# A change to a kernel

A Trainium2 kernel in raw Bass. Each change is traced through the code before it is run; then its result is given, and at the end why.

## The inputs

From the reference program:

~~~python
D_MODEL = 1024
BATCH = 1
SEQ = 256
DEPTH = 1
GRID_W = 64
CTX_LEN = 256
NH_M = 4
DQK_M = D_MODEL // 8
DV_M = D_MODEL // 4
MLSTM_CHUNK = 128
NH_D = 8
DH_D = D_MODEL // 16
Q_BLOCK = 128
ROPE_BASE = 10000.0
N_EXPERTS = 32
TOP_K = 4
D_FF = D_MODEL
SWIGLU_LIMIT = 7.0
SWIGLU_ALPHA = 1.702
EXPERT_BLOCK = 128
NORM_EPS = 1e-6
SPLIT_SIZES = (NH_M * DQK_M, NH_M * DQK_M, NH_M * DV_M, 4 * NH_M, NH_M * DV_M,
               NH_D * 2 * DH_D, NH_D * 2 * DH_D, NH_D * 2 * DH_D, D_MODEL, D_MODEL)
IN_COLS = sum(SPLIT_SIZES)
DEPTH_2 = 2
N_META = 16
BLOCK = 128
PAD = BLOCK - N_META
D_RNN = D_MODEL
LRU_BLOCKS = 8
LRU_BS = D_RNN // LRU_BLOCKS
LRU_C = 8.0
CONV_A = 4
N_Q_HEADS = 16
N_KV_HEADS = 2
HEAD_DIM = 64
Q_PER_KV = N_Q_HEADS // N_KV_HEADS
WINDOW = 128
Q_DIM = N_Q_HEADS * HEAD_DIM
KV_DIM = N_KV_HEADS * HEAD_DIM
EVEN_IN = 2 * D_RNN + Q_DIM + 2 * KV_DIM
EVEN_MIX = D_RNN + Q_DIM
D_SSM = 2 * D_MODEL
SSD_HEADDIM = 64
SSD_HEADS = D_SSM // SSD_HEADDIM
def setup_inputs(seed=0):
    out = dict(first_inputs(seed))
    for name, value in second_inputs(seed + 1).items():
        if name != "x":
            out[name + "_2"] = value
    return out
def setup_inputs(seed=0):
    import zlib
    import numpy as np
    out = dict(_drawn_inputs(seed))
    spreads = {}
    factors = {'mlstm_norm_g': 15.088,
     'diff_norm_g': 9.536,
     'router_b': 3.156,
     'exp_b1': 8.0,
     'exp_b2': 37.553,
     'l0_lru_b_a_2': 40.372,
     'l0_lru_b_x_2': 8.0,
     'l0_ffn_conv_b_2': 5.439,
     'l1_ssm_conv_b_2': 7.747,
     'l1_ffn_conv_b_2': 8.0,
     'norm2_g': 2.673}
    for name, (base, spread) in spreads.items():
        noise = np.random.default_rng([zlib.crc32(name.encode()), seed]).standard_normal(out[name].shape)
        drawn = base * np.exp(spread * noise) if base else spread * noise
        out[name] = jnp.asarray(drawn.astype(out[name].dtype))
    for name, factor in factors.items():
        out[name] = (out[name] * factor).astype(out[name].dtype)
    return out
~~~

## The kernel

This version passes the check below. Parts that the changes do not touch are left out, as marked.

~~~python
import math
from contextlib import ExitStack
import concourse.bass as bass
from concourse import mybir
import numpy as np
F32 = mybir.dt.float32
I32 = mybir.dt.int32
U32 = mybir.dt.uint32
ALU = mybir.AluOpType
ACT = mybir.ActivationFunctionType
AX_X = mybir.AxisListType.X
P = 128
D = 1024
KT = D // P
T = 256
TT = T // P
EPS = 1e-6
NH_M, DV_M = 4, 256
NH_D, DH_D = 8, 64
LAM_INIT = 0.8 - 0.6 * math.exp(-0.3 * 0)
GRID_W, ROPE_BASE = 64, 10000.0
NE, TOPK, FF = 32, 4, 1024
# ... lines 23 to 28 stand in the diff
SLOPES = [2.0 ** (-8.0 * (i + 1) / HEADS2) for i in range(HEADS2)]
FF2 = 2816
FT = FF2 // P
DS = 2 * D
# ... lines 33 to 37 left out
SEG = [0, 272, 416]
STRIP = 432
R = 6
UW = 2048
NL = 2
def layout(items):
    at, out = 0, {}
    for name, n in items:
        out[name] = (at, n)
        at += n
# ... lines 48 to 54 stand in the diff
    ("d_skip", ST), ("gnorm", ST), ("f1_pre", 8), ("f1_post", 8), ("f1_cw", 3 * 44), ("f1_cb", 44)])
CONST, NCONST = layout([
    ("ident", P), ("ones", P), ("before", P), ("perm", P), ("mask", 2 * 512), ("cos", T), ("sin", T),
    ("slot", SLOTS), ("iota", NE), ("slope", HEADS2), ("pen", 3 * L), ("causal", STRIP), ("eps", 1)])
PEN_OFF = -1.0e30
def constants():
    out = np.zeros((P, NCONST), np.float32)
    def put(name, value):
        at, n = CONST[name]
        out[:, at:at + n] = np.asarray(value, np.float32).reshape(-1, n)
# ... lines 65 to 77 left out
    row, col = t[0] // GRID_W, t[0] % GRID_W
# ... lines 79 to 103 left out
def columns(a):
    a = np.asarray(a, np.float32).reshape(-1, P)
    return a.T
def pack_params(i):
    out = np.zeros((P, NPARAM), np.float32)
    def put(name, value):
        at, n = PARAM[name]
        out[:, at:at + n] = np.asarray(value).reshape(-1, n)
    both = np.stack([i["c"][0], i["c_ctx"]])
    put("c", both.reshape(2, KT, P).transpose(2, 1, 0))
    put("ada_b", columns(i["ada_b"]))
    put("norm1_g", columns(i["norm1_g"]))
    put("norm2_g", columns(i["norm2_g"]))
    put("final_g", columns(i["final_norm_g"]))
    put("mnorm_g", columns(i["mlstm_norm_g"]))
    put("dnorm_g", columns(i["diff_norm_g"]))
    lam = np.zeros((P, 4), np.float32)
    lam[:DH_D] = i["diff_lambda"][0].T
# ... lines 122 to 129 stand in the diff
    put("lru_cb", columns(i["l0_lru_conv_b_2"]))
    put("lru_ba", columns(i["l0_lru_b_a_2"]))
    put("lru_bx", columns(i["l0_lru_b_x_2"]))
    put("lru_lam", columns(i["l0_lru_lambda_2"]))
    put("sinks", i["l0_attn_sinks_2"].reshape(2, 8).T)
    for n in (0, 1):
        put(f"f{n}_pre", columns(i[f"l{n}_ffn_pre_norm_2"]))
        put(f"f{n}_post", columns(i[f"l{n}_ffn_post_norm_2"]))
        put(f"f{n}_cw", columns(i[f"l{n}_ffn_conv_w_2"]).reshape(P, 3, 2, FT).transpose(0, 1, 3, 2))
# ... lines 139 to 160 left out
def lay_out(i):
# ... lines 162 to 170 left out
    out = {
        "xT": tokens(i["x"][0]), "ctxT": tokens(i["ctx"][0]), "metaT": tokens(i["meta_tokens_2"]),
        "params": pack_params(i), "consts": constants(),
        "w_ada": units(i["ada_w"][0]),
        "w_proj": np.concatenate([units(a) for a in (q, k, v, o, dq, dk, dv)]),
        "w_gates": gates.reshape(KT, P, 16).transpose(1, 0, 2),
# ... lines 177 to 184 stand in the diff
        "w_l1": units(w1[:, :3 * DS]),
        "w_dt": w1[:, 3 * DS:].reshape(KT, P, SH).transpose(1, 0, 2),
        "w_l1o": deep_units(i["l1_w_out_2"], 1),
    }
# ... lines 189 to 196 left out
class Chain:
    def __init__(self, eng, sem):
        self.eng, self.sem, self.n = eng, sem, 0
    def __call__(self, ins):
        ins.then_inc(self.sem, 1)
        self.n += 1
        self.eng.wait_ge(self.sem, self.n)
class LoopChain:
    def __init__(self, eng, sem, i, per):
        self.eng, self.sem, self.i, self.per, self.n = eng, sem, i, per, 0
    def __call__(self, ins):
        ins.then_inc(self.sem, 1)
        self.n += 1
        self.eng.wait_ge(self.sem, self.i * self.per + self.n)
    def end(self):
        assert self.n == self.per, self.n
class Count:
    def __init__(self):
        self.unit = self.tile = self.out = self.norm = 0
def program(nc, dram, out):
    with ExitStack() as ctx:
# ... lines 218 to 220 left out
        def sem(name):
            if name not in sems:
                sems[name] = ctx.enter_context(nc.semaphore(name))
            return sems[name]
        ring = sb("ring", [P, R, UW])
        par = sb("par", [P, NPARAM])
# ... lines 227 to 231 left out
        bank = ctx.enter_context(nc.psum_tensor("bank", [P, 8, 512], F32))
# ... lines 233 to 235 left out
        def take(*shape, at=None):
            n = int(np.prod(shape))
            a = Place.at if at is None else at
            if at is None:
                Place.at += n
            Place.top = max(Place.top, a + n)
            assert a + n <= ARENA, (a + n, ARENA)
            v = arena[:, a:a + n]
            if len(shape) == 2:
                v = v.rearrange("p (a b) -> p a b", a=shape[0])
            if len(shape) == 3:
                v = v.rearrange("p (a b c) -> p a b c", a=shape[0], b=shape[1])
            return v
# ... lines 249 to 254 left out
        ident, ones = cst("ident"), cst("ones")
# ... lines 256 to 258 left out
        MOE0 = len(stream)
        EU = 12
# ... lines 261 to 279 left out
                eng.wait_ge(sem("unit_used"), at.unit)
# ... lines 281 to 320 left out
                    mm.then_inc(sem("unit_used"), 1)
                    at.unit += 1
        NB_NORM = 5
        def norm_squares(act, src, dst, tiles=KT):
# ... lines 325 to 387 left out
        PA = take(2, 4, 512, at=work)
# ... lines 389 to 394 left out
        Place.at = 0
        u2T = take(KT, T)
        u2tok = take(TT, D)
        sq2 = take(KT, T)
# ... lines 399 to 422 stand in the diff
        Place.at = 0
        ub = take(KT, L)
        sqb = take(KT, L)
# ... lines 426 to 479 left out
        def _(sp):
            def fill(n, src, width):
                if n >= R:
                    sp.wait_ge(sem("unit_used"), n - R + 1)
                sp.dma_start(ring[:, n % R, 0:width], src).then_inc(sem(f"filled{n % R}"), 16)
            for n, (src, width) in enumerate(stream):
                fill(n, src, width)
            def fill_experts(i, e, filled, used, u0, used0):
# ... lines 488 to 494 stand in the diff
                fill_experts(e, e, "filled", "unit_used", MOE0, MOE0)
            sp.wait_ge(sem("most_known"), 1)
            most = sp.value_load(most_i[0:1, 0:1], min_val=0, max_val=T)
            sp.wait_ge(sem("unit_used"), TAIL0)
            with sp.If(most > SLOTS):
                sp.nop().then_inc(sem("more_used"), R)
# ... lines 501 to 511 left out
        def _(act):
            at = Count()
            chain = Chain(act, sem("act_chain"))
            act.dma_start(par[:, :], dram["params"]).then_inc(sem("par_loaded"), 16)
            act.dma_start(xT, dram["xT"]).then_inc(sem("x_loaded"), 16)
            act.dma_start(ctxT[:, :, :], dram["ctxT"]).then_inc(sem("x_loaded"), 16)
            act.dma_start(con[:, :], dram["consts"]).then_inc(sem("con_loaded"), 16)
            act.dma_start(wg[:, :, :], dram["w_gates"]).then_inc(sem("con_loaded"), 16)
            act.dma_start(wr[:, :, :], dram["w_router"]).then_inc(sem("con_loaded"), 16)
            act.dma_start(wdt[:, :, :], dram["w_dt"]).then_inc(sem("con_loaded"), 16)
            act.dma_start(hT[:, :, 0:META], dram["metaT"]).then_inc(sem("con_loaded"), 16)
# ... lines 523 to 537 left out
            def copy_tiles(n_units, dst, width, func=ACT.Copy, done=None, scale=1.0):
                for n in range(2 * n_units):
                    o, free = tile_out(act, at, n % 2 == 1)
                    act.activation(dst(n), o[:, 0:width], func, scale=scale).then_inc(free, 1)
            def copy_tokens(n_units, dst):
                for n in range(n_units):
                    for t in range(4):
                        o, free = tile_out(act, at, t == 3)
                        act.activation(dst[:, t, n * 256:(n + 1) * 256], o[:, 0:256], ACT.Copy).then_inc(free, 1)
# ... lines 547 to 555 left out
            act.activation(gt1[:, :, :], gt1[:, :, :], ACT.Exp, scale=-1.0).then_inc(sem("gate_exp"), 1)
            act.wait_ge(sem("gates_turned"), 1)
            for d in range(2):
                for kind in range(2):
                    ins = act.activation(grow[0:4, d, kind, :], bank[0:4, 2 * d + kind, :], ACT.Copy)
            ins.then_inc(sem("grow_ready"), 1)
            act.wait_ge(sem("acol_turned"), 1)
            act.activation(acol[:, :, :, :], bank[:, 4, 0:32].rearrange("p (a b c) -> p a b c", a=2, b=4),
                           ACT.Copy).then_inc(sem("acol_ready"), 1)
            def decay(i):
# ... lines 566 to 569 left out
                act.activation(emt[:, i % 2, :], bank[:, 2 + i % 2, T:2 * T], ACT.Exp).then_inc(sem("decay_ready"), 1)
# ... lines 571 to 579 left out
            act.activation(rs8[:, 0:4, :], bank[:, 0:2, :].rearrange("p a (b c) -> p (a b) c", c=T), ACT.Sqrt,
                           bias=cst("eps"), scale=1.0 / DV_M).then_inc(sem("a_root"), 1)
            phase(act, 2)
            act.wait_ge(sem("lam_sums"), 1)
            act.activation(lamc[:, 2:4], bank[:, 4, 0:2], ACT.Exp).then_inc(sem("lam_exp"), 1)
            for h in range(NH_D):
# ... lines 586 to 588 left out
                for j in range(4):
                    ins = act.activation(PA[:, h % 2, j, :], bank[:, j, :], ACT.Exp, bias=nm[:, h % 2, j:j + 1],
                                         scale=DH_D ** -0.5, accum_out=den[:, h % 2, j:j + 1])
                ins.then_inc(sem("probs"), 1)
# ... lines 593 to 600 left out
                act.activation(bout[:, h, :], bank[:, 6 + h % 2, 0:T], ACT.Copy).then_inc(sem("bout_ready"), 1)
# ... lines 602 to 605 left out
            act.activation(rs8[:, :, :], bank[:, 0:4, :].rearrange("p a (b c) -> p (a b) c", c=T), ACT.Sqrt,
                           bias=cst("eps"), scale=1.0 / (2 * DH_D)).then_inc(sem("b_root"), 1)
            phase(act, 4)
            for p in range(4):
                for branch in range(2):
                    for c in range(2):
                        o, free = tile_out(act, at, c == 1)
                        act.activation(sg[:, c, :], o[:, 0:T], ACT.Sigmoid).then_inc(free, 1)
# ... lines 614 to 620 left out
            for k in range(KT):
                act.wait_ge(sem("u2_scaled"), k + 1)
                act.activation(u2T[:, k, :], u2T[:, k, :], ACT.Identity, bias=mod[:, 24 + k, 0:1])\
                   .then_inc(sem("u2_ready"), 1)
            for t in range(TT):
                for b in range(2):
                    act.wait_ge(sem("u2_turned"), 2 * t + b + 1)
                    act.activation(u2tok[:, t, b * 512:(b + 1) * 512], bank[:, 2 * t + b, :], ACT.Copy)\
# ... lines 629 to 666 stand in the diff
            act.wait_ge(sem("x2_ready"), 1)
            norm_squares(act, lambda k: xT[:, k, :], lambda k: sq2[:, k, :])
            norm_root(act, at, rs2, T, D)
            phase(act, 9)
            at.unit = TAIL0
            def pre_norm():
                norm_squares(act, lambda k: hT[:, k, :], lambda k: sqb[:, k, :])
                norm_root(act, at, rsb, L, D)
            def result_tiles(parts):
                for k in range(KT):
# ... lines 677 to 680 left out
                    act.activation(ym[:, k, :], o[:, 0:L], ACT.Copy).then_inc(free, 1)
                norm_root(act, at, rsb, L, D)
            def ffn():
                pre_norm()
                for j in range(FT):
                    if j >= 2:
                        act.wait_ge(sem("ffn_conv"), at.ffn + j - 1)
                    for c in range(2):
                        o, free = tile_out(act, at, c == 1)
                        act.activation(up[:, j % 2, c, 2:], o[:, 0:L], ACT.Copy).then_inc(free, 1)
# ... lines 691 to 698 left out
            act.dma_start(wlru[:, :, :, :], dram["w_lru"]).then_inc(sem("lru_loaded"), 16)
            pre_norm()
            chain(act.activation(lru1[:, :], prm("lru_lam", 0, 8), ACT.Abs))
            act.activation(lru1[:, :], lru1[:, :], ACT.Exp, scale=-1.0).then_inc(sem("lam_exps"), 1)
# ... lines 703 to 705 left out
            for n in range(8):
                o, free = tile_out(act, at, n % 2 == 1)
                act.activation(xr[:, n, 3:], o[:, 0:L], ACT.Copy).then_inc(free, 1)
            for n in range(8):
                o, free = tile_out(act, at, n % 2 == 1)
                act.activation(q0[:, n, :], o[:, 0:L], ACT.Copy).then_inc(free, 1)
            o, free = tile_out(act, at, False)
            act.activation(k0, o[:, 0:L], ACT.Copy).then_inc(free, 1)
            o, free = tile_out(act, at, True)
            act.activation(v0[:, 0:2, :], o[:, 0:2 * P].rearrange("p (a b) -> p a b", a=2), ACT.Copy)
            act.activation(v0[0:META, 2, :], o[0:META, 2 * P:3 * P], ACT.Copy).then_inc(free, 1)
# ... lines 717 to 724 left out
            for n in range(8):
                act.activation(th[:, n, :], rg[:, n, :], ACT.Tanh, scale=lru2[:, n:n + 1]).then_inc(sem("lru_tanh"), 1)
            act.wait_ge(sem("lru_tanh"), 8)
            for n in range(8):
                act.activation(rg[:, n, :], rg[:, n, :], ACT.Exp, scale=nlru[:, n:n + 1]).then_inc(sem("lru_decay"), 1)
# ... lines 730 to 742 left out
            for i in range(HEADS2):
                act.wait_ge(sem("swa_negmax"), i + 1)
                b = i % 2
                for t, (t0, n) in enumerate(TOK):
                    act.activation(sc[0:n, b, t, 0:t0 + n], sc[0:n, b, t, 0:t0 + n], ACT.Exp, bias=snm[0:n, b, t:t + 1],
                                   scale=HD ** -0.5, accum_out=sden[0:n, b, t:t + 1])
# ... lines 749 to 814 left out
        def _(dve):
# ... lines 816 to 823 left out
            chain(dve.tensor_scalar(dg[:, :], prm("dnorm_g", 0, 8), 1.0 - LAM_INIT, None, ALU.mult))
# ... lines 825 to 835 left out
            for t in range(4):
                ins = dve.tensor_tensor(gtok[:, t, :], bank[:, 4, t * 16:(t + 1) * 16], prm("gate_b", 0, 16), ALU.add)
# ... lines 838 to 868 left out
            def decay_args(i):
                h, d = i // 2, i % 2
                dve.wait_ge(sem("m_rows"), i + 1)
                for c in range(4):
                    ins = dve.tensor_scalar(E2[:, i % 2, c, :], bank[:, 2 + i % 2, 0:T], acol[:, d, c, h:h + 1], 0.0,
                                            ALU.add, ALU.min)
                ins.then_inc(sem("arg_ready"), 1)
            def weights(i):
# ... lines 877 to 881 left out
                for b in range(2):
                    ins = dve.scalar_tensor_tensor(
# ... lines 884 to 886 left out
            def divide(i):
# ... lines 888 to 891 left out
                for j in range(2):
                    dst = aout[:, 2 * h + j, :] if d == 0 else tmp[:, j, :]
                    ins = dve.tensor_tensor(dst, bank[:, 4, j * T:(j + 1) * T], dinv, ALU.mult)
# ... lines 895 to 922 left out
            for j in range(2):
                ins = dve.tensor_tensor(lamc[:, j:j + 1], prm("lam_p", 2 * j), prm("lam_p", 2 * j + 1), ALU.mult)
            ins.then_inc(sem("lam_prod"), 1)
# ... lines 926 to 929 left out
            for h in range(NH_D):
                dve.wait_ge(sem("scores"), h + 1)
                for j in range(4):
                    ins = dve.reduce_max(mx[:, j:j + 1], bank[:, j, :], AX_X)
# ... lines 934 to 938 left out
                for qt in range(2):
                    chain(dve.tensor_scalar(PA[:, h % 2, qt, :], PA[:, h % 2, qt, :], rden[:, qt:qt + 1], None, ALU.mult))
                    dve.scalar_tensor_tensor(out=PA[:, h % 2, qt, :], in0=PA[:, h % 2, 2 + qt, :],
                                             scalar=rden[:, 2 + qt:3 + qt], in1=PA[:, h % 2, qt, :],
                                             op0=ALU.mult, op1=ALU.add).then_inc(sem("a_ready"), 1)
# ... lines 944 to 946 left out
            for k in range(KT):
                ins = dve.scalar_tensor_tensor(out=bout[:, k, :], in0=bout[:, k, :], scalar=dg[:, k:k + 1],
# ... lines 949 to 965 left out
            for k in range(8):
                o, free = tile_out(dve, at, k % 2 == 1)
                dve.scalar_tensor_tensor(out=xT[:, k, :], in0=o[:, 0:T], scalar=mod[:, 16 + k, 0:1], in1=xT[:, k, :],
                                         op0=ALU.mult, op1=ALU.add).then_inc(free, 1)
# ... lines 970 to 975 left out
            for t in range(TT):
                chain(dve.tensor_tensor(lg[:, t, :], bank[:, 4, t * NE:(t + 1) * NE], prm("router_b", 0, NE), ALU.add))
                chain(dve.max(top[:, t, :], lg[:, t, :]))
                chain(dve.max_index(topi[:, t, :], top[:, t, :], lg[:, t, :]))
                chain(dve.tensor_copy(topf[:, t, :], topi[:, t, :]))
                dve.tensor_scalar(ntop[:, t:t + 1], top[:, t, 0:1], -1.0, None, ALU.mult).then_inc(sem("top_negated"), 1)
                chain(dve.tensor_scalar(chosen[:, t, :], cst("iota"), topf[:, t, 0:1], None, ALU.is_equal))
                for j in range(1, TOPK):
                    ins = dve.scalar_tensor_tensor(out=chosen[:, t, :], in0=cst("iota"), scalar=topf[:, t, j:j + 1],
                                                   in1=chosen[:, t, :], op0=ALU.is_equal, op1=ALU.add)
# ... lines 986 to 1053 stand in the diff
            for k in range(KT):
                ins = dve.scalar_tensor_tensor(out=xT[:, k, :], in0=yacc[:, k, :], scalar=mod[:, 40 + k, 0:1],
                                               in1=xT[:, k, :], op0=ALU.mult, op1=ALU.add)
            ins.then_inc(sem("x2_ready"), 1)
# ... lines 1058 to 1073 left out
            def conv(dst, src, w, b, taps, last):
                chain(dve.tensor_scalar(dst, src[:, 0:L], w(0), b, ALU.mult, ALU.add))
                for k in range(1, taps):
                    ins = dve.scalar_tensor_tensor(out=dst, in0=src[:, k:k + L], scalar=w(k), in1=dst,
# ... lines 1078 to 1080 left out
                    else:
                        ins.then_inc(last, 1)
# ... lines 1083 to 1137 left out
            def swa_probs(i):
# ... lines 1139 to 1142 left out
                for t, (t0, n) in enumerate(TOK):
                    ins = dve.tensor_scalar(sc[0:n, b, t, 0:t0 + n], sc[0:n, b, t, 0:t0 + n], ssk[0:n, b, t:t + 1],
# ... lines 1145 to 1194 left out
            def ssm_args(h):
# ... lines 1196 to 1203 left out
                for c, (t0, n) in enumerate(TOK):
                    ins = dve.tensor_scalar(dec[0:n, h % 2, SEG[c]:SEG[c] + L - t0],
                                            bank[0:n, 2 + h % 2, SEG[c]:SEG[c] + L - t0],
                                            csc[0:n, c, h:h + 1], 0.0, ALU.add, ALU.min)
                ins.then_inc(sem("ssm_args"), 1)
            def ssm_weights(h):
# ... lines 1210 to 1213 left out
                for c, (t0, n) in enumerate(TOK):
                    seg = slice(SEG[c], SEG[c] + L - t0)
                    ins = dve.scalar_tensor_tensor(out=wts[0:n, h % 2, seg], in0=dec[0:n, h % 2, seg],
                                                   scalar=dtc[0:n, c, h:h + 1], in1=cbm[0:n, (h // 4) % 2, seg],
                                                   op0=ALU.mult, op1=ALU.mult)
                ins.then_inc(sem("ssm_weights"), 1)
# ... lines 1220 to 1247 left out
            at.unit += 2 * KT
            at.out += KT
            post_norm("f1_post")
            phase(dve, 20)
            for n in range(21, LAST_PHASE + 1):
                phase(dve, n)
        @block.gpsimd
# ... lines 1255 to 1261 stand in the diff
                phase(pool, n)
        @block.tensor
        def _(pe):
            at = Count()
# ... lines 1266 to 1294 left out
            mm.then_inc(sem("gates_turned"), 1)
# ... lines 1296 to 1403 left out
            pe.wait_ge(sem("norm_root"), 2)
            pe.matmul(bank[:, 5, 0:NE], cst("before"), chosen[:, 0, :], start=True, stop=True)
            pe.matmul(bank[:, 5, NE:2 * NE], cst("before"), chosen[:, 1, :], start=True, stop=False)
            pe.matmul(bank[:, 5, NE:2 * NE], ones, chosen[:, 0, :], start=False, stop=True)
# ... lines 1408 to 1470 stand in the diff
            at.unit = TAIL0
            norm_sums(pe, at, lambda k: sq2[:, k, :], T)
            phase(pe, 9)
# ... lines 1474 to 1501 left out
            mm.then_inc(sem("unit_used"), 1)
# ... lines 1503 to 1588 left out
            for h in range(SH):
# ... lines 1590 to 1595 left out
                for c, (t0, m) in enumerate(TOK):
                    mm = pe.matmul(bank[s:s + 64, 4 + n % 2, t0:L], xt[0:m, c, h * HD:(h + 1) * HD],
                                   wts[0:m, h % 2, SEG[c]:SEG[c] + L - t0], start=(c == 0), stop=(c == 2),
                                   skip_group_check=True)
# ... lines 1600 to 1622 left out
        chain(dve.scalar_tensor_tensor(out=q, in0=q, scalar=1.0 / n, in1=e, op0=ALU.add, op1=ALU.mult))
    chain(dve.scalar_tensor_tensor(out=q, in0=q, scalar=1.0, in1=s, op0=ALU.add, op1=ALU.mult))
    chain(dve.tensor_scalar(e, q, 2.0, None, ALU.mult))
def kernel(**inputs):
# ... lines 1627 to 1630 left out
    dram = {name: nc.dram_tensor(f"in_{name}", a.shape, F32, kind="ExternalInput").ap()
# ... lines 1632 to 1637 left out
~~~

## The check

Each version is built for the chip and then run in the instruction-level simulator with its race detector on. The run must end, and the outputs must be finite and agree with the reference within bounds. A version can fail by a data race, a semaphore race, a deadlock, NaN or inf, wrong values, a read of memory that it has not written, or a refusal by the build. The simulator fills memory that was never written with NaN and refuses most reads of bytes that still belong to an earlier tile.

## Change 1, to the kernel above

~~~diff
--- before.py
+++ after.py
@@ -23,6 +23,17 @@
 SLOTS = 96
 PASSES = -(-T // SLOTS)
 LIMIT, ALPHA = 7.0, 1.702
+GROUP = 32
+ROUNDS = [[(0, 0), (0, 1), (0, 2), (1, 0)], [(2, 0), (2, 1), (1, 1), (1, 2)], [(3, 0), (3, 1), (3, 2), (2, 2)]]
+def pieces(tasks):
+    out = []
+    for j, (b, g) in enumerate(tasks):
+        if out and out[-1][1] == b and out[-1][2] + out[-1][3] == g:
+            q, b0, g0, n = out.pop()
+            out.append((q, b0, g0, n + 1))
+        else:
+            out.append((j, b, g, 1))
+    return out
 META = 16
 L = META + T
 HEADS2, HD = 16, 64
@@ -48,7 +59,7 @@
     return out, at
 PARAM, NPARAM = layout([
     ("c", 2 * KT), ("ada_b", 48), ("norm1_g", 8), ("norm2_g", 8), ("final_g", 8), ("mnorm_g", 8),
-    ("dnorm_g", 8), ("lam_p", 4), ("gate_b", 16), ("router_b", NE), ("b1", NE * 16), ("b2", NE * 8),
+    ("dnorm_g", 8), ("lam_p", 4), ("gate_b", 16), ("router_b", NE), ("b1", NE * 16),
     ("l0_pre", 8), ("l0_post", 8), ("lru_cw", 32), ("lru_cb", 8), ("lru_ba", 8), ("lru_bx", 8),
     ("lru_lam", 8), ("sinks", HEADS2), ("f0_pre", 8), ("f0_post", 8), ("f0_cw", 3 * 44), ("f0_cb", 44),
     ("l1_pre", 8), ("l1_post", 8), ("ssm_cw", 4 * CT), ("ssm_cb", CT), ("dt_bias", 1), ("a_log", 1),
@@ -122,8 +133,7 @@
     put("lam_p", lam)
     put("gate_b", i["mlstm_gate_b"])
     put("router_b", i["router_b"])
-    put("b1", columns(i["exp_b1"]).reshape(P, NE, 2, 8).transpose(0, 1, 3, 2))
-    put("b2", columns(i["exp_b2"]))
+    put("b1", columns(i["exp_b1"]).reshape(P, NE, 2, 4, 2).transpose(0, 1, 3, 2, 4))
     put("l0_pre", columns(i["l0_mix_pre_norm_2"]))
     put("l0_post", columns(i["l0_mix_post_norm_2"]))
     put("lru_cw", columns(i["l0_lru_conv_w_2"]))
@@ -177,8 +187,9 @@
         "w_merge": np.stack(merge, axis=1).reshape(16, P, -1),
         "w_out": units(i["w_out"][0]),
         "w_router": i["router_w"][0].reshape(KT, P, NE).transpose(1, 0, 2),
-        "w_e1": i["exp_w1"][0].reshape(NE, KT, P, 2, 8, P).transpose(0, 4, 2, 1, 3, 5).reshape(NE, 8, P, -1),
-        "w_e2": i["exp_w2"][0].reshape(NE, KT, P, 4, 256).transpose(0, 3, 2, 1, 4).reshape(NE, 4, P, -1),
+        "w_e1": i["exp_w1"][0].reshape(NE, KT, P, 2, 4, 2 * P).transpose(0, 1, 2, 4, 3, 5).reshape(NE, KT, P, -1),
+        "w_e2": i["exp_w2"][0].reshape(NE, 4, 2, P, D).transpose(0, 1, 3, 2, 4).reshape(NE, 4, P, -1),
+        "b2rows": i["exp_b2"][0],
         "w_l0": units(w0),
         "w_lru": np.stack([i["l0_lru_w_a_2"], i["l0_lru_w_x_2"]]).transpose(2, 0, 1, 3),
         "w_l0o": deep_units(wo0, 1),
@@ -399,24 +410,25 @@
         yacc = take(KT, T)
         rs2 = take(T)
         xe = take(KT, SLOTS)
+        ht = take(3, 512)
+        hg = take(2, 2, P)
+        hl = take(2, 2, P)
+        sgm = take(2, 2, P)
         actT = take(KT, SLOTS)
-        yT = take(KT, SLOTS)
         ys = take(D)
         sel = take(TT, SLOTS)
         selg = take(TT, SLOTS)
         sgT = take(TT, P)
-        hg = take(2, SLOTS)
-        hl = take(2, SLOTS)
-        hp = take(2, SLOTS)
-        sgm = take(2, SLOTS)
+        b2r = take(D)
+        gateT = take(T)
         lg = take(TT, NE)
         top = take(TT, 8)
         topf = take(TT, 8)
         chosen = take(TT, NE)
         ntop = take(TT)
         gsum = take(TT)
-        gate = take(TT, NE + 1)
-        place = take(TT, NE + 1)
+        gate = take(TT, NE + 2)
+        place = take(TT, NE + 2)
         slots = take(SLOTS)
         topi = sb("topi", [P, TT, 8], U32)
         most_i = sb("most_i", [P, 1], I32)
@@ -488,7 +500,7 @@
                 for j in range(EU):
                     s = (u0 + j) % R
                     sp.wait_ge(sem(used), i * EU + (used0 + j - R + 1))
-                    name, c = ("w_e1", j) if j < 8 else ("w_e2", j - 8)
+                    name, c = ("w_e1", j) if j < KT else ("w_e2", j - KT)
                     sp.dma_start(ring[:, s, :], dram[name][bass.ds(e, 1), c, :, :].rearrange("a p n -> (a p) n"))\
                       .then_inc(sem(f"{filled}{s}"), 16)
             with sp.Fori(0, NE) as e:
@@ -629,38 +641,51 @@
                        .then_inc(sem("u2tok_ready"), 1)
             for t in range(TT):
                 act.wait_ge(sem("top_negated"), t + 1)
-                act.activation(gate[:, t, 0:NE], lg[:, t, :], ACT.Exp, bias=ntop[:, t:t + 1])\
+                act.activation(gate[:, t, 1:NE + 1], lg[:, t, :], ACT.Exp, bias=ntop[:, t:t + 1])\
                    .then_inc(sem("gate_exps"), 1)
+            act.wait_ge(sem("gate_turned"), 1)
+            act.activation(gateT[0:NE, :], bank[0:NE, 6, 0:T], ACT.Copy).then_inc(sem("gateT_ready"), 1)
             phase(act, 6)
-            def expert_act(i, e, used, u0, x):
-                act.wait_ge(sem(x + "sg_turned"), i + 1)
+            def gathered(n, x):
+                act.wait_ge(sem(x + "gathered"), n)
                 for b in range(2):
                     ins = act.activation(xe[:, 4 * b:4 * b + 4, :],
-                                         bank[:, b, 0:4 * SLOTS].rearrange("p (a b) -> p a b", a=4), ACT.Copy)
+                                         bank[:, 4 + b, 0:4 * SLOTS].rearrange("p (a b) -> p a b", a=4), ACT.Copy)
                 ins.then_inc(sem(x + "xe_ready"), 1)
-                act.activation(sgT[0:SLOTS, :, :], bank[0:SLOTS, 0:2, 512 - P:512], ACT.Copy)\
-                   .then_inc(sem(x + "sgT_ready"), 1)
-                for j in range(8):
-                    act.wait_ge(sem(x + "h_read"), i * 8 + (j + 1))
-                    act.activation(sgm[:, j % 2, :], hg[:, j % 2, :], ACT.Sigmoid, scale=ALPHA)\
+            def gates_turned(n, x):
+                act.wait_ge(sem(x + "sg_turned"), n)
+                act.activation(sgT[0:SLOTS, :, :], bank[0:SLOTS, 4, 0:T], ACT.Copy).then_inc(sem(x + "sgT_ready"), 1)
+            def expert_act(i, m, used, u0, x):
+                act.wait_ge(sem(used), i * EU + (u0 + KT))
+                for r in range(2):
+                    act.activation(ht[:, r, :], bank[:, r, :], ACT.Copy).then_inc(sem(x + "ht_ready"), 1)
+                gates_turned(m + 1, x)
+                for r in range(3):
+                    act.wait_ge(sem(x + "biased"), i * 3 + (r + 1))
+                    act.activation(sgm[:, r % 2, :, :], hg[:, r % 2, :, :], ACT.Sigmoid, scale=ALPHA)\
                        .then_inc(sem(x + "sig_ready"), 1)
-                for o in range(8):
-                    act.wait_ge(sem(used), i * EU + (u0 + 8 + (2 if o < 4 else 4)))
-                    act.activation(yT[:, o, :], bank[:, 4 + o // 4, (o % 4) * SLOTS:(o % 4 + 1) * SLOTS],
-                                   ACT.Identity, bias=par[:, bass.ds(e * 8 + (PARAM["b2"][0] + o), 1)])\
-                       .then_inc(sem(x + "y_ready"), 1)
-                for b in range(2):
-                    act.wait_ge(sem(x + "y_turned"), i * 2 + (b + 1))
-                    act.activation(ys[0:SLOTS, b * 512:(b + 1) * 512], bank[0:SLOTS, 6 + b, :], ACT.Copy)\
-                       .then_inc(sem(x + "ys_ready"), 1)
+                gathered(m + 2, x)
+                act.wait_ge(sem(used), i * EU + (u0 + EU))
+                for r, tasks in enumerate(ROUNDS):
+                    y = bank[:, 6 + r // 2, (r % 2) * 256:(r % 2 + 1) * 256]
+                    for q, b, g, n in pieces(tasks):
+                        for j, w in ((0, n),) if q == 0 and g == 0 else [(j, 1) for j in range(n)]:
+                            ins = act.activation(ys[(g + j) * GROUP:(g + j + w) * GROUP, b * 256:(b + 1) * 256],
+                                                 y[(q + j) * GROUP:(q + j + w) * GROUP, :], ACT.Copy)
+                ins.then_inc(sem(x + "ys_ready"), 1)
+            gathered(1, "")
             with act.Fori(0, NE) as e:
                 expert_act(e, e, "unit_used", MOE0, "")
+            gates_turned(NE + 1, "")
             phase(act, 7)
             most = act.value_load(most_i[0:1, 0:1], min_val=0, max_val=T)
             with act.If(most > SLOTS):
+                act.nop().then_inc(sem("more_ys_ready"), 1)
                 with act.Fori(0, PASSES - 1) as b:
+                    gathered(b * (NE + 1) + 1, "more_")
                     with act.Fori(0, NE) as e:
-                        expert_act(b * NE + e, e, "more_used", R, "more_")
+                        expert_act(b * NE + e, b * (NE + 1) + e, "more_used", R, "more_")
+                    gates_turned(b * (NE + 1) + (NE + 1), "more_")
             with act.Else():
                 act.nop()
             phase(act, 8)
@@ -986,68 +1011,93 @@
                     if j < TOPK - 1:
                         chain(ins)
                 ins.then_inc(sem("chosen_ready"), 1)
+            for c in (0, NE + 1):
+                chain(dve.memset(gate[:, :, c:c + 1], 0.0))
             for t in range(TT):
                 dve.wait_ge(sem("gate_exps"), t + 1)
                 dve.wait_ge(sem("chosen_ready"), t + 1)
-                chain(dve.tensor_tensor(gate[:, t, 0:NE], gate[:, t, 0:NE], chosen[:, t, :], ALU.mult))
-                chain(dve.reduce_sum(gsum[:, t:t + 1], gate[:, t, 0:NE], AX_X))
+                chain(dve.tensor_tensor(gate[:, t, 1:NE + 1], gate[:, t, 1:NE + 1], chosen[:, t, :], ALU.mult))
+                chain(dve.reduce_sum(gsum[:, t:t + 1], gate[:, t, 1:NE + 1], AX_X))
                 chain(dve.reciprocal(gsum[:, t:t + 1], gsum[:, t:t + 1]))
-                chain(dve.tensor_scalar(gate[:, t, 0:NE], gate[:, t, 0:NE], gsum[:, t:t + 1], None, ALU.mult))
+                dve.tensor_scalar(gate[:, t, 1:NE + 1], gate[:, t, 1:NE + 1], gsum[:, t:t + 1], None, ALU.mult)\
+                   .then_inc(sem("gate_ready"), 1)
+            dve.wait_ge(sem("gate_ready"), TT)
             chain(dve.memset(place[:, :, :], -1.0))
-            chain(dve.memset(gate[:, :, NE:NE + 1], 0.0))
             dve.wait_ge(sem("ranked"), 1)
             for t in range(TT):
-                chain(dve.scalar_tensor_tensor(out=place[:, t, 0:NE], in0=bank[:, 5, t * NE:(t + 1) * NE], scalar=1.0,
+                chain(dve.scalar_tensor_tensor(out=place[:, t, 1:NE + 1], in0=bank[:, 5, t * NE:(t + 1) * NE], scalar=1.0,
                                                in1=chosen[:, t, :], op0=ALU.add, op1=ALU.mult))
-                chain(dve.tensor_scalar(place[:, t, 0:NE], place[:, t, 0:NE], -1.0, None, ALU.add))
+                chain(dve.tensor_scalar(place[:, t, 1:NE + 1], place[:, t, 1:NE + 1], -1.0, None, ALU.add))
             chain(dve.reduce_max(gsum[:, 0:1], bank[:, 5, 2 * NE:3 * NE], AX_X))
             dve.tensor_copy(most_i[:, :], gsum[:, 0:1]).then_inc(sem("most_known"), 1)
             chain(dve.tensor_copy(slots[:, :], cst("slot")))
-            def select(e, chain):
+            for b in range(4):
+                dve.wait_ge(sem("b2_gated"), b + 1)
+                dve.tensor_copy(yacc[:, 2 * b:2 * b + 2, :], bank[:, b, :].rearrange("p (a b) -> p a b", a=2))
+            def select(c, n, x):
                 for t in range(TT):
-                    dve.tensor_scalar(sel[:, t, :], slots[:, :], place[:, t, bass.ds(e, 1)], None, ALU.is_equal)
-                    ins = dve.tensor_scalar(selg[:, t, :], slots[:, :], place[:, t, bass.ds(e, 1)],
-                                            gate[:, t, bass.ds(e, 1)], ALU.is_equal, ALU.mult)
-                return ins
-            def expert_dve(i, e, used, u0, x):
-                lc = LoopChain(dve, sem(x + "expert_chain"), i, 16)
-                for j in range(8):
-                    dve.wait_ge(sem(used), i * EU + (u0 + j + 1))
-                    h = bank[:, 2 + j % 2, :]
-                    col = PARAM["b1"][0] + 2 * j
-                    dve.tensor_scalar(hg[:, j % 2, :], h[:, 0:SLOTS], par[:, bass.ds(e * 16 + col, 1)], LIMIT,
-                                      ALU.add, ALU.min)
-                    dve.tensor_scalar(hl[:, j % 2, :], h[:, SLOTS:2 * SLOTS], par[:, bass.ds(e * 16 + (col + 1), 1)],
-                                      LIMIT, ALU.add, ALU.min).then_inc(sem(x + "h_read"), 1)
-                    dve.wait_ge(sem(x + "h_read"), i * 8 + (j + 1))
-                    lc(dve.tensor_scalar(hl[:, j % 2, :], hl[:, j % 2, :], -LIMIT, 1.0, ALU.max, ALU.add))
-                    lc(dve.tensor_tensor(hp[:, j % 2, :], hg[:, j % 2, :], hl[:, j % 2, :], ALU.mult))
-                    if j >= 1:
-                        dve.wait_ge(sem(x + "sig_ready"), i * 8 + j)
-                        dve.tensor_tensor(actT[:, j - 1, :], hp[:, (j - 1) % 2, :], sgm[:, (j - 1) % 2, :], ALU.mult)
-                dve.wait_ge(sem(x + "sig_ready"), i * 8 + 8)
-                dve.tensor_tensor(actT[:, 7, :], hp[:, 1, :], sgm[:, 1, :], ALU.mult).then_inc(sem(x + "act_ready"), 1)
+                    ins = dve.tensor_scalar(sel[:, t, :], slots[:, :], place[:, t, bass.ds(c, 1)], None, ALU.is_equal)
+                ins.then_inc(sem(x + "sel_ready"), 1)
+            def select_gates(c, n, x):
+                for t in range(TT):
+                    ins = dve.tensor_scalar(selg[:, t, :], slots[:, :], place[:, t, bass.ds(c, 1)],
+                                            gate[:, t, bass.ds(c, 1)], ALU.is_equal, ALU.mult)
+                ins.then_inc(sem(x + "selg_ready"), 1)
+            def accumulate(m, x):
+                for b, at_bank in enumerate((6, 7, 2, 3)):
+                    dve.wait_ge(sem(x + "scattered"), m * 4 + (b + 1))
+                    dve.tensor_tensor(yacc[:, 2 * b:2 * b + 2, :], yacc[:, 2 * b:2 * b + 2, :],
+                                      bank[:, at_bank, :].rearrange("p (a b) -> p a b", a=2), ALU.add)\
+                       .then_inc(sem(x + "acc_read"), 1)
+            def expert_dve(i, m, e, used, u0, x):
+                lc = LoopChain(dve, sem(x + "expert_chain"), i, 6)
+                select_gates(e, m, x)
+                dve.wait_ge(sem(x + "xe_ready"), m + 1)
+                select(e + 2, m, x)
+                dve.wait_ge(sem(used), i * EU + (u0 + KT))
+                dve.tensor_copy(ht[:, 2, :], bank[:, 2, :]).then_inc(sem(x + "ht2_ready"), 1)
+                def activate(r):
+                    dve.wait_ge(sem(x + "sig_ready"), i * 3 + (r + 1))
+                    for q, b, g, n in pieces(ROUNDS[r]):
+                        ins = dve.tensor_tensor(actT[:, 2 * b:2 * b + 2, g * GROUP:(g + n) * GROUP],
+                                                hl[:, r % 2, :, q * GROUP:(q + n) * GROUP],
+                                                sgm[:, r % 2, :, q * GROUP:(q + n) * GROUP], ALU.mult)
+                    return ins
+                for r, tasks in enumerate(ROUNDS):
+                    dve.wait_ge(sem(x + "h_turned"), i * 3 + (r + 1))
+                    h = bank[:, (3, 0, 1)[r], :]
+                    for q, b, g, n in pieces(tasks):
+                        for c in range(4):
+                            dst = (hg, hl)[c // 2][:, r % 2, c % 2, q * GROUP:(q + n) * GROUP]
+                            ins = dve.tensor_scalar(dst, h[:, c * P + q * GROUP:c * P + (q + n) * GROUP],
+                                                    par[:, bass.ds(e * 16 + (PARAM["b1"][0] + 4 * b + c), 1)], LIMIT,
+                                                    ALU.add, ALU.min)
+                    ins.then_inc(sem(x + "biased"), 1)
+                    dve.wait_ge(sem(x + "biased"), i * 3 + (r + 1))
+                    lc(dve.tensor_scalar(hl[:, r % 2, :, :], hl[:, r % 2, :, :], -LIMIT, 1.0, ALU.max, ALU.add))
+                    lc(dve.tensor_tensor(hl[:, r % 2, :, :], hl[:, r % 2, :, :], hg[:, r % 2, :, :], ALU.mult))
+                    if r >= 1:
+                        activate(r - 1)
+                activate(2).then_inc(sem(x + "act_ready"), 1)
                 lc.end()
-                dve.wait_ge(sem(x + "sg_turned"), i + 1)
-                select(e + 1, chain).then_inc(sem(x + "sel_ready"), 1)
-                for b in range(4):
-                    dve.wait_ge(sem(x + "scattered"), i * 4 + (b + 1))
-                    dve.tensor_tensor(yacc[:, 2 * b:2 * b + 2, :], yacc[:, 2 * b:2 * b + 2, :],
-                                      bank[:, b, :].rearrange("p (a b) -> p a b", a=2), ALU.add)\
-                       .then_inc(sem(x + "acc_read"), 1)
+                accumulate(m, x)
             phase(dve, 6)
-            select(0, chain).then_inc(sem("sel_ready"), 1)
+            select(1, 0, "")
             with dve.Fori(0, NE) as e:
-                expert_dve(e, e, "unit_used", MOE0, "")
+                expert_dve(e, e, e, "unit_used", MOE0, "")
+            select_gates(NE, NE, "")
+            accumulate(NE, "")
             phase(dve, 7)
             most = dve.value_load(most_i[0:1, 0:1], min_val=0, max_val=T)
             with dve.If(most > SLOTS):
                 with dve.Fori(0, PASSES - 1) as b:
                     dve.tensor_scalar(slots[:, :], slots[:, :], float(SLOTS), None, ALU.add).then_inc(sem("more_slots"), 1)
                     dve.wait_ge(sem("more_slots"), b + 1)
-                    select(0, chain).then_inc(sem("more_sel_ready"), 1)
+                    select(1, 0, "more_")
                     with dve.Fori(0, NE) as e:
-                        expert_dve(b * NE + e, e, "more_used", R, "more_")
+                        expert_dve(b * NE + e, b * (NE + 1) + e, e, "more_used", R, "more_")
+                    select_gates(NE, NE, "more_")
+                    accumulate(b * (NE + 1) + NE, "more_")
             with dve.Else():
                 dve.nop()
             phase(dve, 8)
@@ -1255,7 +1305,8 @@
         def _(pool):
             for n in range(1, 6):
                 phase(pool, n)
-            pool.memset(yacc[:, :, :], 0.0)
+            pool.memset(ys[:, :], 0.0).then_inc(sem("ys_ready"), 1)
+            pool.dma_start(b2r[0:NE, :], dram["b2rows"]).then_inc(sem("b2_loaded"), 16)
             for n in range(6, 8):
                 phase(pool, n)
             for n in range(8, LAST_PHASE + 1):
@@ -1408,63 +1459,94 @@
             pe.matmul(bank[:, 5, 2 * NE:3 * NE], ones, chosen[:, 0, :], start=True, stop=False)
             pe.matmul(bank[:, 5, 2 * NE:3 * NE], ones, chosen[:, 1, :], start=False, stop=True)\
               .then_inc(sem("ranked"), 1)
+            pe.wait_ge(sem("gate_ready"), TT)
+            for t in range(TT):
+                mm = pe.transpose(bank[0:NE, 6, t * P:(t + 1) * P], gate[:, t, 1:NE + 1], ident)
+            mm.then_inc(sem("gate_turned"), 1)
+            pe.wait_ge(sem("gateT_ready"), 1)
+            pe.wait_ge(sem("b2_loaded"), 16)
+            for o in range(KT):
+                mm = pe.matmul(bank[:, o // 2, (o % 2) * T:(o % 2 + 1) * T], b2r[0:NE, o * P:(o + 1) * P], gateT[0:NE, :],
+                               start=True, stop=True)
+                if o % 2 == 1:
+                    mm.then_inc(sem("b2_gated"), 1)
             phase(pe, 6)
-            def expert_pe(i, sel_n, filled, used, u0, x):
-                pe.wait_ge(sem(x + "sel_ready"), sel_n)
-                pe.wait_ge(sem(x + "acc_read"), i * 4)
+            def gather(n, x):
+                pe.wait_ge(sem(x + "sel_ready"), n)
                 for k in range(KT):
                     for t in range(TT):
-                        pe.matmul(bank[:, k // 4, (k % 4) * SLOTS:(k % 4 + 1) * SLOTS],
+                        mm = pe.matmul(bank[:, 4 + k // 4, (k % 4) * SLOTS:(k % 4 + 1) * SLOTS],
                                        u2tok[:, t, k * P:(k + 1) * P], sel[:, t, :], start=(t == 0), stop=(t == TT - 1))
+                mm.then_inc(sem(x + "gathered"), 1)
+            def turn_gates(n, x):
+                pe.wait_ge(sem(x + "selg_ready"), n)
                 for t in range(TT):
-                    mm = pe.transpose(bank[0:SLOTS, t, 512 - P:512], selg[:, t, :], ident)
+                    mm = pe.transpose(bank[0:SLOTS, 4, t * P:(t + 1) * P], selg[:, t, :], ident)
                 mm.then_inc(sem(x + "sg_turned"), 1)
-                pe.wait_ge(sem(x + "xe_ready"), i + 1)
+            def scatter(n_ys, n_sg, x):
+                pe.wait_ge(sem(x + "ys_ready"), n_ys)
+                pe.wait_ge(sem(x + "sgT_ready"), n_sg)
+                for b, at_bank in enumerate((6, 7, 2, 3)):
+                    for c in range(2):
+                        o = 2 * b + c
+                        mm = pe.matmul(bank[:, at_bank, c * T:(c + 1) * T], ys[0:SLOTS, o * P:(o + 1) * P],
+                                       sgT[0:SLOTS, :, :], start=True, stop=True)
+                    mm.then_inc(sem(x + "scattered"), 1)
+            def expert_pe(i, m, filled, used, u0, x):
                 def unit(j):
                     n = u0 + j
                     s = n % R
                     pe.wait_ge(sem(f"{filled}{s}"), i * (16 * (EU // R)) + 16 * (n // R + 1))
                     return s
-                for j in range(8):
-                    s = unit(j)
-                    if j >= 2:
-                        pe.wait_ge(sem(x + "h_read"), i * 8 + (j - 1))
+                pe.wait_ge(sem(x + "xe_ready"), m + 1)
+                for k in range(KT):
+                    s = unit(k)
+                    for r, tasks in enumerate(ROUNDS):
+                        for q, (b, g) in enumerate(tasks):
+                            mm = pe.matmul(bank[q * GROUP:(q + 1) * GROUP, r, :], xe[:, k, g * GROUP:(g + 1) * GROUP],
+                                           ring[:, s, b * 512:(b + 1) * 512], start=(k == 0), stop=(k == KT - 1))
+                    mm.then_inc(sem(used), 1)
+                turn_gates(m + 1, x)
+                for r in range(3):
+                    if r == 2:
+                        pe.wait_ge(sem(x + "ht2_ready"), i + 1)
+                    else:
+                        pe.wait_ge(sem(x + "ht_ready"), i * 2 + (r + 1))
+                    for c in range(4):
+                        mm = pe.transpose(bank[:, (3, 0, 1)[r], c * P:(c + 1) * P], ht[:, r, c * P:(c + 1) * P], ident)
+                    mm.then_inc(sem(x + "h_turned"), 1)
+                scatter(i + 1, m + 1, x)
+                gather(m + 2, x)
+                pe.wait_ge(sem(x + "act_ready"), i + 1)
+                pe.wait_ge(sem(x + "acc_read"), m * 4 + 2)
+                for j in range(4):
+                    s = unit(KT + j)
                     for c in range(2):
-                        for k in range(KT):
-                            mm = pe.matmul(bank[:, 2 + j % 2, c * SLOTS:(c + 1) * SLOTS],
-                                           ring[:, s, k * 256 + c * P:k * 256 + (c + 1) * P], xe[:, k, :],
-                                           start=(k == 0), stop=(k == KT - 1))
+                        k = 2 * j + c
+                        for r, tasks in enumerate(ROUNDS):
+                            for q, (b, g) in enumerate(tasks):
+                                mm = pe.matmul(bank[q * GROUP:(q + 1) * GROUP, 6 + r // 2, (r % 2) * 256:(r % 2 + 1) * 256],
+                                               actT[:, k, g * GROUP:(g + 1) * GROUP],
+                                               ring[:, s, c * D + b * 256:c * D + (b + 1) * 256],
+                                               start=(k == 0 and r != 1), stop=(k == KT - 1), skip_group_check=True)
                     mm.then_inc(sem(used), 1)
-                pe.wait_ge(sem(x + "act_ready"), i + 1)
-                for j in range(4):
-                    s = unit(8 + j)
-                    for c in range(2):
-                        o = 2 * j + c
-                        for k in range(KT):
-                            mm = pe.matmul(bank[:, 4 + o // 4, (o % 4) * SLOTS:(o % 4 + 1) * SLOTS],
-                                           ring[:, s, k * 256 + c * P:k * 256 + (c + 1) * P], actT[:, k, :],
-                                           start=(k == 0), stop=(k == KT - 1))
-                    mm.then_inc(sem(used), 1)
-                for o in range(8):
-                    pe.wait_ge(sem(x + "y_ready"), i * 8 + (o + 1))
-                    mm = pe.transpose(bank[0:SLOTS, 6 + o // 4, (o % 4) * P:(o % 4 + 1) * P], yT[:, o, :], ident)
-                    if o % 4 == 3:
-                        mm.then_inc(sem(x + "y_turned"), 1)
-                pe.wait_ge(sem(x + "ys_ready"), i * 2 + 2)
-                pe.wait_ge(sem(x + "sgT_ready"), i + 1)
-                for o in range(8):
-                    mm = pe.matmul(bank[:, o // 2, (o % 2) * T:(o % 2 + 1) * T], ys[0:SLOTS, o * P:(o + 1) * P],
-                                   sgT[0:SLOTS, :, :], start=True, stop=True)
-                    if o % 2 == 1:
-                        mm.then_inc(sem(x + "scattered"), 1)
+                pe.wait_ge(sem(x + "acc_read"), m * 4 + 4)
+            gather(1, "")
             with pe.Fori(0, NE) as e:
-                expert_pe(e, e + 1, "filled", "unit_used", MOE0, "")
+                expert_pe(e, e, "filled", "unit_used", MOE0, "")
+            turn_gates(NE + 1, "")
+            scatter(NE + 1, NE + 1, "")
             phase(pe, 7)
             most = pe.value_load(most_i[0:1, 0:1], min_val=0, max_val=T)
             with pe.If(most > SLOTS):
                 with pe.Fori(0, PASSES - 1) as b:
+                    m0 = b * (NE + 1)
+                    gather(m0 + 1, "more_")
                     with pe.Fori(0, NE) as e:
-                        expert_pe(b * NE + e, b * (NE + 1) + e + 1, "more_filled", "more_used", 0, "more_")
+                        expert_pe(b * NE + e, m0 + e, "more_filled", "more_used", 0, "more_")
+                    turn_gates(m0 + (NE + 1), "more_")
+                    scatter(b * NE + (NE + 1), m0 + (NE + 1), "more_")
+                    pe.wait_ge(sem("more_acc_read"), m0 * 4 + 4 * (NE + 1))
             with pe.Else():
                 pe.nop()
             phase(pe, 8)
~~~

### Trace

1. Hunks in order.
 - `ROUNDS`, `pieces`: 12 (b, g) tasks in three rounds of four 32-partition quadrants.
 - `PARAM`, `b1`: `b2` is dropped and `b1` reordered to half/cc within b.
 - `w_e1`, `w_e2`, `b2rows`: new weight layouts.
 - Arena: `ht`, larger `hg/hl/sgm`, `b2r`, `gateT` are added; `yT`, `hp` go; `gate`/`place` are NE+2 wide.
 - SP: the unit split stays 8 + 4, now written with `KT`.
 - ACT: gate exps at columns 1..32, `gateT`, `gathered`, `gates_turned`, `ht` copies, `ys` copies.
 - DVE: padded columns, `yacc` from banks 0-3, `select`/`select_gates`/`accumulate`, rounds.
 - Pool: `ys` memset, `b2r` DMA.
 - PE: gate transpose in bank 6, b2 in 0-3, gather 4-5, h in 0-2, transposes in 3, 0, 1, scatter in 6, 7, 2, 3, second product in 6-7.

2. Pieces by hand. Round 0: (0,0,0,3), (3,1,0,1). Round 1: (0,2,0,2), (2,1,1,2). Round 2: (0,3,0,3), (3,2,2,1). All twelve (b, g) pairs occur once. The `ys` copies take single groups unless q and g are both 0, so sources start at 0, 32, 64 or 96. Coverage of `ys[0:96]` is complete.

3. Are the weight and bias layouts consistent? `w_e1` becomes (k, p, b, half, 256), so columns `b*512` hold gate 256 then linear 256. Transpose chunk c is half c//2, sub-block c%2, matching `(hg, hl)[c // 2]`. `b1` column 4b+c is the same index. `w_e2` unit j holds rows 2j and 2j+1 at `c*D`, and `actT[:, 2*b:2*b+2]` uses k = 2b+cc. These agree.

4. Does accumulation survive `start=(k == 0 and r != 1)`? At k=0, r=0 starts in bank 6 over all four quadrants, which clears the whole bank's bits there. The Trainium skill's PSUM page states that a matmul without the first flag overwrites where the bit is clear, so r=1 in columns 256-511 overwrites at k=0 and adds later. r=2 has bank 7 alone. h rounds have one bank each and one quadrant per q. Sound.

5. b2 stage. PE waits `gate_ready` 2, transposes into bank 6, ACT copies to `gateT`, PE waits `gateT_ready` and `b2_loaded` 16, and writes banks 0-3. ACT's earlier reads of banks 0-3 for `u2tok` precede the `gateT` copy in ACT's queue, which is strict FIFO. `ranked` is issued before the wait on `gate_ready`, and DVE raises `gate_ready` before waiting for `ranked`, so no cycle forms. `yacc` is copied after each `b2_gated`. Bank 5, read for `place`, is not touched until `gather(1)`, after `sel_ready`.

6. Padded columns. `select(1)` is expert 0; expert e runs `select_gates(e)` (expert e-1; column 0 has place -1 and gate 0) and `select(e + 2)` (expert e+1). At e=31 the column is 33, inside width 34, and matches no slot. All of `place` is memset before the ranks. Legal and written.

7. Counts. `sel_ready` 1 then m+2; `gathered` and `xe_ready` 1 then m+2; `selg_ready` m+1, last 33; `scattered` 4 per m, last 132; `ht_ready` 2 per i; `expert_chain` 2 calls in 3 rounds = 6, equal to `per`. In the second pass m advances by 33 per b, and `more_ys_ready` starts from the nop: 33 after 32 experts, met by `scatter(b*NE + 33)`. No hang appears.

8. `ys_ready` is raised by Pool and by ACT. Can the wait for 1 be met by either? ACT's first increment follows `used` for unit 12 of expert 0, which PE issues after passing `ys_ready >= 1`; only Pool can supply that 1.

9. Double buffers. `hg[:, 0]` and `sgm[:, 0]` are reused in round 2. DVE runs `activate(0)` at r=1 after `sig_ready` 1, before round 2's writes. ACT rewrites `sgm[:, 0]` only after `biased` 3, which DVE raises after `activate(0)`. `hl` is separated by the LoopChain waits.

10. Banks through one expert, m = i = 0.
 - Banks 0-2 receive h. ACT copies 0 and 1, DVE copies 2. Transposes into bank 0 (r=1) come after `ht_ready` 1 was waited at r=0; into bank 1 (r=2) after `ht_ready` 2.
 - Bank 4: `turn_gates` after `xe_ready` 1; `gather(2)` after `scatter` waited `sgT_ready` 1. Closed.
 - Bank 2 in `scatter`: DVE's read is closed by `ht2_ready` 1.
 - Banks 6-7: second product waits `acc_read` 2; `ys` reads are closed by the next `ys_ready`.
 - Bank 3: see the next step.

11. Who has finished with bank 3 when `scatter` writes it? At r=0 PE transposes into `bank[:, 3, ...]` and raises `h_turned` 1. DVE waits `h_turned` 1 and runs eight `tensor_scalar` reads of `h = bank[:, (3, 0, 1)[r], :]`, the last raising `biased` 1. PE meanwhile waits `ht_ready` 2 at r=1 and `ht2_ready` 1 at r=2, then `scatter(1, 1, x)`, whose fourth bank is 3: `for b, at_bank in enumerate((6, 7, 2, 3))`.

12. Which waits could stand between? `ht_ready` 1 and 2 come from ACT's copies of banks 0 and 1. `ht2_ready` is DVE's copy of bank 2, which sits before the round loop and therefore before the bank 3 reads. `ys_ready` 1 is Pool's memset. `sgT_ready` 1 comes from `gates_turned(m + 1, x)`, which ACT runs before its first wait on `biased`. `selg_ready` is raised at the top of `expert_dve`. PE never waits on `biased`; `act_ready` is waited only after `scatter` and `gather`. Nothing closes this.

13. Could a middle expert close it? At e=16 `ys_ready` 17 is expert 15's and `acc_read` 64 was taken at the end of expert 15; both precede expert 16's bank 3 reads. The same gap exists in each of 32 trips. The engines have separate instruction streams and order each other only through semaphores. If DVE is late, PE writes the full bank 3 while round 0 is still being biased: same bank, same partitions, overlapping columns, and a bank collision as well.

14. Do banks 0 and 1, read in rounds 1 and 2, have the same gap? Their next writer is the following expert's h product, after `act_ready`, which DVE raises after all three rounds. Only bank 3 is exposed.

15. Space: the MoE region grows by 4356 - 1536 = 2820 floats; ARENA's size is in left-out lines, so no total can be formed.

16. Weighing: layouts, counts, accumulation and the other bank handovers hold. The one fault is the PE scatter into bank 3 against DVE's round-0 `tensor_scalar` reads, unordered in every expert. A race detector should meet it at the first expert, whatever the numbers come out as; if timing happened to favour DVE, the values alone would be right. The forecast is a data race on PSUM bank 3.

Verdict before the run: it fails with a data race (chance of passing: 7 in 100).

### Result

The version failed with a data race.

~~~text
PsumBankConflict: PSUM bank conflict (core 0): DVE READ(bank) and the earlier PE WRITE(bank) both use PSUM bank 3, partitions 0-31, and nothing orders them: the earlier instruction is PE instruction #1749 and engine DVE is only synchronized with PE instructions through #1734.
Prior Instruction I-8258 :  PE Matmult out=[dt.float32@bank_set+1536:[[4096, 128], [1, 256]]] in=[dt.float32@arena_set+14464:[[31744, 96], [1, 256]], dt.float32@arena_set+13824:[[31744, 96], [1, 128]]] start_tensor_calc=True stop_tensor_calc=True tile_size=(128, 128) tile_position=(0, 0) 
Current Instruction I-3246 : DVE TensorScalarPtr out=[dt.float32@arena_set+10752:[[31744, 128], [1, 96]]] in=[dt.float32@bank_set+1536:[[4096, 128], [1, 96]], dt.float32@par_set:R[DVE_tmp_3253][[1358, 128], [1, 1]], 7] op0=AluOpType.add reverse0=False op1=AluOpType.min reverse1=False apply_transpose=False is_tensor_scalar_addr=False is_scalar_tensor_tensor=False is_tensor_tensor_scan=False negate_second_output=False 
~~~

## Trying a fix

Steps 11 to 13 found it: PE #1749 is the first bank 3 `scatter` matmul, 15 after #1734, round 0's last transpose; the DVE `TensorScalarPtr` is round 0's bias read. PE needs `biased`. Step 10's bank 4 closure lacks `xe_ready` NE+1 at both tails, so `turn_gates` gains it.

~~~diff
--- before.py
+++ after.py
@@ -1480,4 +1480,5 @@
                 mm.then_inc(sem(x + "gathered"), 1)
             def turn_gates(n, x):
+                pe.wait_ge(sem(x + "xe_ready"), n)
                 pe.wait_ge(sem(x + "selg_ready"), n)
                 for t in range(TT):
@@ -1516,4 +1517,5 @@
                         mm = pe.transpose(bank[:, (3, 0, 1)[r], c * P:(c + 1) * P], ht[:, r, c * P:(c + 1) * P], ident)
                     mm.then_inc(sem(x + "h_turned"), 1)
+                pe.wait_ge(sem(x + "biased"), i * 3 + 1)
                 scatter(i + 1, m + 1, x)
                 gather(m + 2, x)
~~~

`biased` i*3+1 follows every round 0 read of bank 3, and DVE needs only `h_turned`, already raised, so no cycle forms. `xe_ready` n repeats a wait inside the loop and, at both tails, orders ACT's last bank 4 copy before `turn_gates`; ACT raises it after its wait on `gathered`, without waiting for `turn_gates`. No space changes. The remaining risk is a value error or a left-out bank use that the early stop hid. Chance of passing: 84 in 100.

The patched version failed with a data race.

~~~text
RaceCondition: Single-core race (core 0)
WRITE(arena) without proper synchronization with prior op READ(arena) which is DVE instruction #461, but this WRITE is only synchronized with DVE instructions through #460.
Prior Instruction I-3360 : DVE TensorTensor wait:S[sig_ready]>=R[DVE_tmp_3243] out=[dt.float32@arena_set+12288:[[31744, 128], [1, 192]]] in=[dt.float32@arena_set+11264:[[31744, 128], [128, 2], [1, 96]], dt.float32@arena_set+11776:[[31744, 128], [128, 2], [1, 96]]] op=AluOpType.mult 
[cut]
~~~

### A second try, on top of the first

The first fault is gone: bank 3 passes, and a second fault now shows. DVE #461 is the first piece of `activate(0)`: it reads `hl[:, 0]` at 11264 and `sgm[:, 0]` at 11776 into `actT` at 12288. The writer is cut off. The code fits DVE's own round 2 bias, which writes `hl[:, 0]`: the last `lc` in round 1 is #460, DVE's newest completion wait, and `h_turned` 3 does not depend on `activate(0)`. Step 9 is thus wrong about `hl`. The change set it off by keeping the product in `hl` instead of `hp`. ACT's `sgm[:, 0]` is covered by `biased` 3. DVE must wait for `activate(r - 1)`, through `lc`, so `per` becomes 8. Across experts `act_ready`, then `used`, closes the rest.

~~~diff
--- before.py
+++ after.py
@@ -1051,5 +1051,5 @@
                        .then_inc(sem(x + "acc_read"), 1)
             def expert_dve(i, m, e, used, u0, x):
-                lc = LoopChain(dve, sem(x + "expert_chain"), i, 6)
+                lc = LoopChain(dve, sem(x + "expert_chain"), i, 8)
                 select_gates(e, m, x)
                 dve.wait_ge(sem(x + "xe_ready"), m + 1)
@@ -1078,5 +1078,5 @@
                     lc(dve.tensor_tensor(hl[:, r % 2, :, :], hl[:, r % 2, :, :], hg[:, r % 2, :, :], ALU.mult))
                     if r >= 1:
-                        activate(r - 1)
+                        lc(activate(r - 1))
                 activate(2).then_inc(sem(x + "act_ready"), 1)
                 lc.end()
~~~

After `activate(0)` DVE waits for its last piece, so round 2 can overwrite `hl[:, 0]`. Calls per expert are two in each of three rounds plus two, equal to 8, so `lc.end()` holds and the count continues across experts and passes. `activate(2)` keeps its single `act_ready`. No cross-engine wait is added, so no cycle appears. A further hidden race or a value error remains possible. Chance of passing: 84 in 100.

The patched version passed the check.

The last run passes, which confirms both the bank 3 and the `hl` repair; the patched version was not run on a chip. The patch cures the fault and keeps the change. The wait on `activate(1)` is extra order, and `biased` before all of `scatter` also holds banks 6, 7 and 2. The bank 4 `xe_ready` hunk is unproven alone. The first try's "The remaining risk is a value error or a left-out bank use" was false: a race in printed lines remained.

## Why change 1 failed

Before the change `scatter` followed `ys_ready`, which came after the second product and so after `act_ready`; every DVE read of `h` was closed by then. The change moves `scatter` ahead of `act_ready`.

The Trainium skill's PSUM page makes the collision real on a chip: the hardware neither arbitrates nor stalls on one bank and quadrant, and a colliding read mostly returns wrong data. A late read would also find scattered output in place of `h`. A chip run can therefore be harmed; this was not run.

The second fault has its own rule: the check does not take DVE's queue order as closing a read before a write by DVE itself; a completion at or after the read must have been waited for, or an explicit drain of DVE must stand between the two. Before the change the `h_read` wait and the `hl` `lc` of the next `j` came after the product's read of `hp` and before `hp` was rewritten, so they closed that read. In the rounds no such wait lay between. No run shows a chip harmed by this write after a read on one in-order engine, so the second try's wait may do no more than satisfy the check; the wait on `biased` is one that a chip needs.

The trace in hindsight. Steps 11 and 12 decided the first fault.

Step 16, "the other bank handovers hold", is false, and so is step 14, "Only bank 3 is exposed", if read beyond the three transpose banks. After expert 31, `turn_gates(NE + 1, "")` wrote bank 4 with no wait for ACT's copy from the 33rd `gather`: the last `xe_ready` PE had waited for was 32. The tail of each further pass had the same gap. The patched version waits for `xe_ready` in `turn_gates`; no run showed this gap failing.

Step 9, "`hl` is separated by the LoopChain waits", is false: both round 1 `lc` waits preceded `activate(0)`. The second run names that read as unordered; the writer is cut off in its message, and the passing run fits DVE's round 2 bias. Step 16's "The one fault is the PE scatter into bank 3" is therefore false as well.

Step 15 formed no total, because `ARENA`'s size is in left-out lines; the build accepted it.

To carry over. Before each write to a PSUM bank that another engine reads, find the wait that orders the write after that engine's last read of the bank, in this trip or an earlier one, and check the copy of the sequence after the loop separately, since it lacks the waits at the top of the next trip. For a buffer that one engine reads and rewrites, check that between the two stands an explicit drain of that engine, or a wait that covers the completion of the read or of a later compute instruction of that engine, directly or through another engine.
